# A change to a kernel

A Trainium2 kernel in Tile. Each change is traced through the code before it is run; then its result is given, and at the end why.

## The inputs

From the reference program:

~~~python
D_MODEL = 1024
BATCH = 1
SEQ = 512
DEPTH = 1
DEC_BATCH = 8
DEC_SEQ = 1
PAST_LEN = 1024
PAGE_SIZE = 128
MIX_WIDTH = D_MODEL
NSA_HEADS = 8
NSA_HEAD_DIM = 64
NSA_KV_GROUPS = 2
NSA_REP = NSA_HEADS // NSA_KV_GROUPS
NSA_WIDTH = NSA_HEADS * NSA_HEAD_DIM
CMP_BLOCK = 32
CMP_STRIDE = 16
CMP_RATIO = CMP_BLOCK // CMP_STRIDE
SLC_BLOCK = 64
SLC_TOPN = 16
WINDOW = 512
Q_BLOCK = 64
HGRN_HEADS = 4
HGRN_DK = 128
HGRN_DV = 128
HGRN_WIDTH = HGRN_HEADS * HGRN_DV
HGRN_CHUNK = 16
N_GROUPS = 4
EXPERTS_PER_GROUP = 4
N_EXPERTS = N_GROUPS * EXPERTS_PER_GROUP
EXPERT_TOPK = 2
D_EXPERT = 256
NORM_EPS = 1e-6
KV_COLS = NSA_KV_GROUPS * 2 * NSA_HEAD_DIM
NSA_GATE_COLS = 3 * NSA_HEADS
HGRN_QK_COLS = HGRN_HEADS * HGRN_DK
HGRN_V_COLS = HGRN_HEADS * HGRN_DV
IN_COLS = NSA_WIDTH + 3 * KV_COLS + NSA_GATE_COLS + 2 * HGRN_QK_COLS + 2 * HGRN_V_COLS
kernel_name = 'hymba_nsa_hgrn2_hmoe_step'
~~~

The reference program's inputs, by name, type and shape:

~~~text
x_prompt: float32 [1, 512, 1024]
x_sample: float32 [8, 1, 1024]
c_prompt: float32 [1, 1024]
c_sample: float32 [8, 1024]
cache_cmp_kv: float32 [1, 80, 128, 2, 2, 64]
cache_slc_kv: float32 [1, 80, 128, 2, 2, 64]
cache_win_kv: float32 [1, 8, 512, 2, 2, 64]
state_hgrn: float32 [1, 8, 4, 128, 128]
page_table: int32 [8, 8]
w_ada: float32 [1, 1024, 6144]
b_ada: float32 [1, 6144]
g_pre_mix: float32 [1, 1024]
g_post_mix: float32 [1, 1024]
g_pre_ffn: float32 [1, 1024]
g_post_ffn: float32 [1, 1024]
w_in: float32 [1, 1024, 3352]
w_phi1: float32 [1, 2, 32, 64, 64]
b_phi1: float32 [1, 2, 64]
w_phi2: float32 [1, 2, 64, 64]
g_nsa_out: float32 [1, 512]
hgrn_lb_logits: float32 [2, 512]
g_hgrn_out: float32 [1, 4, 128]
w_out: float32 [1, 1024, 1024]
w_route_group: float32 [1, 1024, 4]
b_route_group: float32 [1, 4]
w_route_expert: float32 [1, 1024, 16]
b_route_expert: float32 [1, 16]
w_exp_gate: float32 [1, 16, 1024, 256]
w_exp_up: float32 [1, 16, 1024, 256]
w_exp_down: float32 [1, 16, 256, 1024]
~~~

## The kernel

This version passes the check below. Parts that the changes do not touch are left out, as marked.

~~~python
import itertools
import math
from contextlib import ExitStack
import numpy as np
import concourse.bass as bass
import concourse.tile as tile
from concourse import mybir
from concourse.masks import make_identity
F32 = mybir.dt.float32
F32R = mybir.dt.float32r
BF = mybir.dt.bfloat16
F16 = mybir.dt.float16
# ... lines 13 to 16 left out
PSUM = bass.MemoryType.PSUM
DRAM = bass.MemoryType.DRAM
D = 1024
T = 520
NP = 512
# ... lines 22 to 54 left out
def body(tc, I, O):
    nc = tc.nc
    es = ExitStack()
    dve, act, pool, pe, sp = nc.vector, nc.scalar, nc.gpsimd, nc.tensor, nc.sync
    def stage():
        return es.enter_context(ExitStack())
    def open_pool(name, bufs, stack, side="left"):
# ... lines 62 to 65 left out
    def ps_t():
        return psp.tile([128, 512], F32, name="pt", bufs=2)
    def ps_o():
        return psp.tile([128, 512], F32, name="po", bufs=1)
    def ps_f():
# ... lines 71 to 73 left out
    def split(src, hi, lo, eng=None):
        act.activation(hi, src, AF.Copy)
        (eng or dve).tensor_tensor(lo, src, hi.bitcast(F32), op=ALU.subtract)
    def en(i):
        return {"d": dve, "p": pool}[ENG[i]]
    def copied(i, dst, src):
        if ENG[i] == "a":
            act.activation(dst, src, AF.Copy)
        else:
            en(i).tensor_copy(dst, src)
    def rsq(pl, ss, scale, out=None):
# ... lines 85 to 89 left out
        dve.tensor_scalar(x, ss, scale, EPS, op0=ALU.mult, op1=ALU.add)
# ... lines 91 to 102 left out
    def rstd(ss):
        act.activation(ss, ss, AF.Sqrt, scale=1.0 / D, bias=epst[0:ss.shape[0]])
# ... lines 105 to 128 left out
    H2 = dr.tile([T, D], F32, name="H2")
    Y = dr.tile([T, D], F32, name="Y")
    X1 = dr.tile([5, 128, D], F32, name="X1")
    MOD = dr.tile([2, 128, 512], F32, name="MOD")
    cT = cst.tile([128, KT, 32], F32, name="cT")
    sp.dma_start(cT, I["cT"])
    ident = cst.tile([128, 128], F32, name="ident")
    make_identity(nc, ident)
# ... lines 137 to 147 left out
    act.activation(sT, cT, AF.Silu)
    def paged(t, j0, n, src):
        with tc.manual_schedule(engines={sp.engine}):
            _, rs = nc.values_load_multi_w_load_instructions(
                ptab[0:1, j0:j0 + n], engines=[sp.engine], min_val=0, max_val=79,
                skip_runtime_bounds_check_because="page table entries are page numbers")
            for p in range(n):
                sp.dma_start(t[:, p], I[src][bass.ds(rs[p], 1)].rearrange("o p f -> p (o f)"))
# ... lines 156 to 169 stand in the diff
        lo, hi = slice(0, 64), slice(64, 128)
        if gq == 0:
            dve.scalar_tensor_tensor(mod[hi], mod[hi], 1.0, bg[hi, 1], op0=ALU.add, op1=ALU.mult)
        elif gq == 1:
            dve.tensor_tensor(mod[lo], mod[lo], bg[lo, 1], op=ALU.mult)
        else:
            dve.scalar_tensor_tensor(mod[lo], mod[lo], 1.0, bg[lo, 1], op0=ALU.add, op1=ALU.mult)
            dve.tensor_tensor(mod[hi], mod[hi], bg[hi, 1], op=ALU.mult)
        if gq:
            sp.dma_start(MOD[gq - 1], mod)
    s_nsa = stage()
    nsa_ = open_pool("nsa_", 1, s_nsa, "right")
    mixT = [None] * 4 + [nsa_.tile([128, T], F32, name=f"mixT{f}") for f in range(4, 8)]
    msn = nsa_.tile([128, 8, 32], F32, name="msn")
# ... lines 184 to 190 stand in the diff
    mslot = [lambda dt, *shp, c=c: mx_.tile([128, *shp], dt, name=f"mh{c}") for c in range(4)]
    s_nb = stage()
    nso = open_pool("nso", 1, s_nb, "right")
    s_h = stage()
    hp = open_pool("hp", 1, s_h, "right")
    C1, C2 = math.sqrt(2.0 / math.pi), 0.044715
    def gelu2(x, u):
        act.activation(u, x, AF.Square)
        dve.tensor_scalar(u, u, C2, 1.0, op0=ALU.mult, op1=ALU.add)
        dve.tensor_tensor(u, u, x, op=ALU.mult)
        act.activation(u, u, AF.Tanh, scale=C1)
# ... lines 202 to 205 left out
    sp.dma_start(w1c, I["wphi"])
    w2c = pc_.tile([64, 2, 64], F32, name="w2c")
    sp.dma_start(w2c, I["wphi2"])
    b1c = pc_.tile([64, 2], F32, name="b1c")
    sp.dma_start(b1c, I["b1"])
    cw = open_pool("cw", 1, s_cw)
    cq = open_pool("cq", 2, s_cw)
    def sample_compress():
# ... lines 214 to 218 left out
        for b in range(8):
# ... lines 220 to 222 left out
            p = (ps_f, ps_o)[b % 2]()
# ... lines 224 to 231 left out
            for k in range(2):
                act.activation(Bs[:, k, :, 0:64].rearrange("p g (b n) -> p g b n", n=8), vw[64:128, k], AF.Copy)
# ... lines 234 to 238 left out
            p2 = ps_t()
# ... lines 240 to 244 left out
            act.activation(KCS[:, b, :], p2[:, 0:64], AF.Copy, scale=0.5)
            act.activation(VCS[pb2:pb2 + 64, b // 2, :], p2[pb2:pb2 + 64, 64:192], AF.Copy, scale=0.5)
# ... lines 247 to 249 left out
    hhi = hp.tile([128, KT, T], F32R, name="hhi")
    hlo = hp.tile([128, KT, T], F32R, name="hlo")
    mod0 = p0.tile([128, 512], F32, name="mod0")
    ssx = p0.tile([128, 5], F32, name="ssx")
    xnT = p0.tile([128, KT, T], F32, name="xnT")
    modT = p0.tile([128, 4, 4, 32], F32, name="modT")
    wr0 = pc_.tile([128, KT, 128], F32, name="wr0")
    junk = p0.tile([128, D], F32, name="junk")
    act.dma_start(ptab, I["pt"])
# ... lines 259 to 264 stand in the diff
        act.dma_start(xin, I["xp"][t] if t < 4 else I["xs"])
        act.activation(junk[:n], xin, AF.Square, accum_out=ssx[:n, t:t + 1])
        r = rsq(p0, ssx[:n, t:t + 1], 1.0 / D)
        dve.tensor_scalar(xin, xin, r, None, op0=ALU.mult)
        for kk in range(2):
            pt = ps_t()
            for k in range(4):
                pe.transpose(pt[:, 128 * k:128 * k + n], xin[:, (4 * kk + k) * 128:(4 * kk + k + 1) * 128], ident[:n, :n])
            src = pt.rearrange("p (k t) -> p k t", k=4)[:, :, 0:n]
            dst = xnT[:, 4 * kk:4 * kk + 4, t * 128:t * 128 + n]
            if kk:
                act.activation(dst, src, AF.Copy)
# ... lines 277 to 282 left out
    was = itertools.cycle([lambda c=c: mslot[c](F32, D) for c in range(4)] + [lambda: p0.tile([128, D], F32, name="wa", bufs=1)] * NWA)
    samples = sample_compress()
    play(ORD_A, x=all_normed(), a=ada(0, lambda: next(was)(), lambda: ps_mm()[:, 0], mod0), s=steps(samples, ORD_A.count("s")))
    act.dma_start(wr0, I["wi"][0])
    wi0 = [mslot[c](F32R, KT, 128) for c in (2, 3)]
    split(wr0, *wi0)
    pt = ps_t()
    for c in range(4):
        pe.transpose(pt[:, 128 * c:128 * c + 128], mod0[:, 128 * c:128 * c + 128], ident)
    act.activation(modT, pt.rearrange("p (c q r) -> p c q r", c=4, q=4), AF.Copy)
    x = xnT[:, :, NP:T]
# ... lines 294 to 297 left out
    split(x, hhi[:, :, NP:T], hlo[:, :, NP:T])
    for k in range(KT):
        sh, g1 = (modT[:, k % 4, q + k // 4, 8:9] for q in (0, 2))
        x = xnT[:, k, 0:NP]
        act.activation(hhi[:, k, 0:NP], x, AF.Identity, scale=g1, bias=sh)
        (pool if k in POOLK else dve).tensor_scalar(x, x, g1, sh, op0=ALU.mult, op1=ALU.add)
        dve.tensor_tensor(hlo[:, k, 0:NP], x, hhi[:, k, 0:NP].bitcast(F32), op=ALU.subtract)
    s0.close()
    wip = open_pool("wip", 2, s_h, "right")
    def proj(ft, q=sp):
        if ft:
            wr = wip.tile([128, KT, 128], F32, name="wr", bufs=1)
            q.dma_start(wr, I["wi"][ft])
# ... lines 311 to 327 left out
    for g in range(2):
        KA.append(nso.tile([128, 2, 32 + 2 * NP], F32R, name=f"ka{g}"))
# ... lines 330 to 333 left out
    SL = [2.0 ** -(h + 1) for h in range(8)]
    GT = nso.tile([128, 4, 3, 8], F32, name="GT")
    gfn = nso.tile([24, 8], F32, name="gfn")
    def nsa_kv(ft):
        br, kind = ft // 2, ft % 2
        o = wip.tile([128, T], F32, name="kvt")
        act.activation(v2(o), proj(ft, act), AF.Copy)
        sp.dma_start(O["kvT"][ft], o)
        if br == 0:
            for par in range(2):
                for g in range(2):
                    src = o[64 * g:64 * g + 64, 0:NP].rearrange("p (n s r) -> p r s n", s=8, r=2)[:, par]
                    pool.tensor_copy(cp[64 * par:64 * par + 64, kind, :, g, :], src)
        elif kind == 0:
            pool.tensor_copy(kvn[:, br - 1], o[:, NP:T])
            for g in range(2):
                a, b = slice(64 * g, 64 * g + 64), slice(64 - 64 * g, 128 - 64 * g)
                src, ks = o[a, 0:NP].rearrange("p (k n) -> p k n", k=4), KS[g]
                act.activation(ks[a, 0, br - 1], src, AF.Copy)
                act.activation(ks[b, 0, br - 1], src, AF.Copy)
                dve.tensor_tensor(ks[a, 1, br - 1], src, ks[a, 0, br - 1].bitcast(F32), op=ALU.subtract)
                dve.tensor_tensor(ks[b, 1, br - 1], src, ks[a, 0, br - 1].bitcast(F32), op=ALU.subtract)
        else:
            pt = ps_t()
            for t in range(4):
                pe.transpose(pt[:, 128 * t:128 * t + 128], o[:, 128 * t:128 * t + 128], ident)
            dve.tensor_copy(VT[:, :, br - 1, :], pt.rearrange("p (t c) -> p t c", t=4))
            pt = ps_t()
            pe.transpose(pt[0:8, 0:128], o[:, NP:T], ident)
            dve.tensor_copy(VN[:, br - 1, :], pt[0:8, 0:128])
    def nsa_q(ft):
        o = wip.tile([128, T], F32, name="kvt")
        act.activation(v2(o), proj(6 + ft, act), AF.Copy, scale=-0.125)
        pool.tensor_copy(qn[:, ft], o[:, NP:T])
        for par in range(2):
            h = 2 * ft + par
            a, b = slice(64 * par, 64 * par + 64), slice(64 - 64 * par, 128 - 64 * par)
            if h % 4 == 0:
                QS.append(nso.tile([128, 4, NP], F32R, name=f"qs{h // 4}"))
            qs = QS[h // 4][:, h % 4]
            act.activation(qs[a], o[a, 0:NP], AF.Copy, scale=1.0 / SL[h])
            dve.scalar_tensor_tensor(qs[b], o[a, 0:NP], 1.0 / SL[h], qs[a].bitcast(F32), op0=ALU.mult, op1=ALU.subtract)
    def nsa_gates():
# ... lines 377 to 379 left out
        act.dma_start(wgr, I["wg"])
# ... lines 381 to 387 left out
        gf = wip.tile([24, T], F32, name="kvt")
        act.activation(v2(gf), p[0:24, :, 0:260], AF.Sigmoid)
        pool.tensor_copy(gfn, gf[:, NP:T])
        pt = ps_t()
        for t in range(4):
            pe.transpose(pt[:, 32 * t:32 * t + 24], gf[:, 128 * t:128 * t + 128], ident[0:24, 0:24])
        dve.tensor_copy(GT, pt[:, 0:128].rearrange("p (t c) -> p t c", t=4)[:, :, 0:24].rearrange("p t (h b) -> p t b h", b=3))
    def prompt_compress():
        pool.memset(Vb, 0.0)
        p = ps_f()
# ... lines 398 to 404 left out
        act.activation(Bs, p4[64:128], AF.Copy)
# ... lines 406 to 410 left out
        p2 = ps_f()
        pe.matmul(p2[0:64, 0:64], w2c[:, 0, :], hid[:, 0], start=True, stop=True)
        kcf = pc_.tile([64, 64], F32, name="kcf")
        act.activation(kcf, p2[0:64, 0:64], AF.Copy, scale=0.5)
        for g in range(2):
            src = kcf[:, 32 * g:32 * g + 32]
            for a in (slice(0, 64), slice(64, 128)):
                act.activation(KC[g][a, 0, :], src, AF.Copy)
# ... lines 419 to 423 left out
        for hh in range(4):
            a = slice(32 * hh, 32 * hh + 32)
# ... lines 426 to 444 left out
    hq = hgo.tile([128, 4, T], F32, name="hq")
    hk = hgo.tile([128, 4, T], F32, name="hk")
    hl = hgo.tile([128, 4, T], F32, name="hl")
    hv = hgo.tile([128, 4, 512], F32, name="hv")
    lbt = sm.tile([128, 6, 4], F32, name="lbt", bufs=1)
    act.dma_start(lbt[:, 0:2, :], I["lb"])
# ... lines 451 to 458 left out
    act.dma_start(gh, I["gh"])
    def hgrn_projections():
        for h in range(4):
# ... lines 462 to 464 left out
            act.activation(v2(hk[:, h]), p, AF.Sigmoid, scale=-1.0)
            dve.tensor_scalar(hl[:, h], hl[:, h], lbt[:, 5, h:h + 1], lbt[:, 4, h:h + 1], op0=ALU.mult, op1=ALU.add)
            pool.tensor_scalar(hk[:, h], hk[:, h], lbt[:, 5, h:h + 1], None, op0=ALU.mult)
        for h in range(4):
            yield
            p = proj(10 + h, act)
            sg = wip.tile([128, T], F32, name="kvt")
            act.activation(v2(sg), p, AF.Sigmoid)
            dve.tensor_tensor(v2(hq[:, h]), v2(sg), p, op=ALU.mult)
        for h in range(4):
            yield
            p = proj(18 + h, act)
            sg = wip.tile([128, T], F32, name="kvt")
# ... lines 478 to 484 stand in the diff
        for h in range(4):
            yield
            o = wip.tile([128, T], F32, name="kvt")
            act.activation(v2(o), proj(22 + h, act), AF.Copy)
            pt = ps_t()
# ... lines 490 to 498 stand in the diff
    sp.dma_start(ts, I["ts"])
    tw = sa.tile([128, 512], F16, name="tw")
    sp.dma_start(tw, I["tw"])
    tcs = sa.tile([128, 64], F32, name="tcs")
    sp.dma_start(tcs, I["tcs"])
    gm = sa.tile([128, 128], F32, name="gm")
    sp.dma_start(gm, I["gm"])
    jj = sa.tile([128, 2, 14], F32, name="jj")
    sp.dma_start(jj, I["jj"])
    s24 = sa.tile([24, 35], F32, name="s24")
    sp.dma_start(s24, I["s24"])
    def sample_attention():
        rg = sa.tile([24, 8, 3], F32, name="rg")
        dve.tensor_tensor(rg, gfn.unsqueeze(2).to_broadcast([24, 8, 3]), s24[:, 32:35].unsqueeze(1).to_broadcast([24, 8, 3]), op=ALU.mult)
        p = ps_t()
# ... lines 514 to 520 left out
        for h in range(8):
            a, d = slice(64 * (h % 2), 64 * (h % 2) + 64), slice(64 * (h // 4), 64 * (h // 4) + 64)
            act.activation(qb[d, :, h], qn[a, h // 2], AF.Copy, scale=-1.0)
        for b in range(8):
            sp.dma_start(VCS[64 * (b % 2) + 63:64 * (b % 2) + 64, b // 2, :], VN[b:b + 1, 0, :])
# ... lines 526 to 530 left out
        for r in range(2):
            p = ps_t()
# ... lines 533 to 546 left out
        p = ps_t()
# ... lines 548 to 560 left out
        for r in range(2):
# ... lines 562 to 568 left out
            for bb in range(4):
                b = 4 * r + bb
                w_ = sa.tile([128, 512], F32, name="wnp", bufs=4)
                sp.dma_start(w_, I["cw"][b, :, 0])
                act.activation(w_[:, 0:1], kvn[:, 1, b:b + 1], AF.Copy)
                WNK.append(w_)
            for bb in range(4):
# ... lines 576 to 580 left out
                sp.dma_start(w_, I["cw"][b, :, 1])
                vnr = sa.tile([1, 128], F32, name="vnr", bufs=1)
                sp.dma_start(vnr, VN[b:b + 1, 1, :])
# ... lines 584 to 586 left out
            P = sa.tile([128, 1025], F32, name="Ps", bufs=1)
            for q in range(2):
                S = ps_t()
                for bb in range(4):
                    pe.matmul(S[32 * bb:32 * bb + 32, :], qb[:, 4 * r + bb, :], SLK[bb][:, 4 * q:4 * q + 4, :], start=True, stop=True)
                dve.tensor_tensor(P[:, 512 * q:512 * q + 512], S, ts[:, 512 * q:512 * q + 512], op=ALU.add)
            W = ps_t()
# ... lines 594 to 596 left out
            blk = P[:, 64:960].rearrange("p (j c) -> p j c", c=64)
            pool.tensor_tensor(blk, blk, pen[:, r].unsqueeze(2).to_broadcast([128, 14, 64]), op=ALU.add)
            pool.tensor_copy(P[:, 1024:1025], sn[:, r])
            m4 = sa.tile([128, 6], F32, name="m4", bufs=2)
            dve.tensor_reduce(m4[:, 0:1], P, axis=AX.X, op=ALU.max)
            Pw = sa.tile([128, 512], F32, name="Pw", bufs=1)
            dve.tensor_tensor_reduce(out=Pw, in0=W, in1=tw, scale=1.0, scalar=-1e30, op0=ALU.add, op1=ALU.max, accum_out=m4[:, 1:2])
            dve.tensor_scalar(m4[:, 0:2], m4[:, 0:2], -1.0, None, op0=ALU.mult)
            act.activation(P, P, AF.Exp, bias=m4[:, 0:1], accum_out=m4[:, 2:3])
# ... lines 606 to 609 left out
            pool.tensor_scalar(P, P, m4[:, 4:5], None, op0=ALU.mult)
            pool.tensor_scalar(Pw, Pw, m4[:, 5:6], None, op0=ALU.mult)
            pool.tensor_copy(pcd[:, r, 0, 63:64], P[:, 1024:1025])
            pool.tensor_copy(pcd[:, r, 1], pcd[:, r, 0])
            blocks = [P[:, 128 * j:128 * j + 128] for j in range(8)] + [Pw[:, 128 * j:128 * j + 128] for j in range(4)]
            blocks.append(pcd[:, r].rearrange("p a b -> p (a b)"))
            po = ps_o()
            for b0 in range(0, 13, 4):
                m = min(4, 13 - b0)
                yield
                pt = ps_t()
                for q in range(m):
                    pe.transpose(pt[:, 128 * q:128 * q + 128], blocks[b0 + q], ident)
                PTs = sa.tile([128, 4, 128], F32, name="PTs", bufs=2)
                act.activation(PTs[:, 0:m], pt[:, 0:128 * m].rearrange("p (b q) -> p b q", b=m), AF.Copy)
                yield
                for q in range(m):
                    j = b0 + q
                    for bb in range(4):
                        b = 4 * r + bb
                        bs = slice(32 * bb, 32 * bb + 32)
# ... lines 631 to 635 left out
                        else:
                            a = slice(64 * (b % 2), 64 * (b % 2) + 64)
                            pe.matmul(o, PTs[a, q, bs], VCS[a, b // 2, :], start=False, stop=True)
            yield
            os_ = sa.tile([128, 128], F32, name="os", bufs=1)
            act.activation(os_, po[:, 0:128], AF.Copy)
            pt = ps_t()
            pe.transpose(pt[:, 0:128], os_, ident)
            pv4 = pt[:, 0:128].rearrange("p (b w) -> p w b", b=4)
            for h in range(8):
                a, d = slice(64 * (h % 2), 64 * (h % 2) + 64), slice(64 * (h // 4), 64 * (h // 4) + 64)
                dve.tensor_copy(msn[a, h // 2, 4 * r:4 * r + 4], pv4[d, h, :])
# ... lines 648 to 654 stand in the diff
    mhs = [m(F32R, 2, NP) for m in mslot]
    mhi, mlo = ([mhs[2 * q + f // 2][:, f % 2] for f in range(4)] for q in range(2))
    s_hm = stage()
    hmx = open_pool("hmx", 1, s_hm)
    act.activation(hl[:, :, 0:NP], hl[:, :, 0:NP], AF.Ln)
    OC = hq[:, :, 0:NP].rearrange("p h (c v) -> p h c v", c=4)
    ssq = hmx.tile([128, 4, 4], F32, name="ssq")
    qj = hmx.tile([128, 4, 4, 4, 32], F32, name="qj")
# ... lines 663 to 669 left out
    def mix(h):
        pt = ps_t()
        for c in range(4):
            pe.transpose(pt[:, 128 * c:128 * c + 128], hl[:, h, 128 * c:128 * c + 128], ident)
        lt = hmx.tile([128, 4, 128], F32, name="lt")
        copied(h, lt, pt.rearrange("p (c d) -> p c d", c=4))
        yield
        pb = ps_t()
# ... lines 678 to 680 left out
        copied(4 + h, B, pb.rearrange("p (c j t) -> p c j t", c=4, j=4))
# ... lines 682 to 684 left out
        en(8 + h).tensor_tensor(dl, B, bm.unsqueeze(3).to_broadcast([128, 4, 4, 32]), op=ALU.subtract)
        sx = sxs[h % 2]
        en(12 + h).tensor_tensor(sx[:, 0], be.unsqueeze(2).to_broadcast([128, 4, 4]), bm, op=ALU.subtract)
        copied(12 + h, sx[:, 1], bm)
        for j in range(3):
            en(12 + h).tensor_tensor(sx[:, 2 + j, :, 0:3 - j], bm[:, :, j + 1:4], bm[:, :, j:j + 1].to_broadcast([128, 4, 3 - j]), op=ALU.subtract)
        copied(12 + h, sx[:, 5, 0, :], be)
        e1 = hmx.tile([128, 4, 4, 32], F32, name="e1")
        act.activation(e1, dl, AF.Exp)
        act.activation(dl, dl, AF.Exp, scale=-1.0)
# ... lines 695 to 698 left out
        q4 = hq[:, h, 0:NP].rearrange("p (c j t) -> p c j t", c=4, j=4)
        k4 = hk[:, h, 0:NP].rearrange("p (c j t) -> p c j t", c=4, j=4)
        en(16 + h).tensor_tensor(diag, q4, e1, op=ALU.mult)
        KM = hmx.tile([128, 4, 4, 32], F32, name="KM")
        en(20 + h).tensor_tensor(KM, k4, dl, op=ALU.mult)
        ks_ = hmx.tile([128, 4, 4, 32], F32, name="kst")
        en(24 + h).tensor_tensor(ks_, KM, bc(sx[:, 0]), op=ALU.mult)
        for j in range(3):
            en(28 + h).tensor_tensor(qj[:, j, :, j + 1:4, :], diag[:, :, j + 1:4, :], bc(sx[:, 2 + j, :, 0:3 - j], 3 - j), op=ALU.mult)
        QE = hmx.tile([128, 4, 4, 32], F32, name="QE")
        en(32 + h).tensor_tensor(QE, diag, bc(sx[:, 1]), op=ALU.mult)
        yield
        pt = ps_t()
        for c in range(4):
            pe.transpose(pt[:, 128 * c:128 * c + 128], ks_[:, c], ident)
        KT_ = hmx.tile([128, 4, 128], F32, name="KTt")
        copied(36 + h, KT_, pt.rearrange("p (c d) -> p c d", c=4))
        pa = ps_t()
# ... lines 717 to 722 left out
        pk = ps_f()
        for c in range(4):
            pe.matmul(pk[:, 128 * c:128 * c + 128], KT_[:, c], hv[:, c, 128 * h:128 * h + 128], start=True, stop=True)
        S = hmx.tile([128, 4, 128], F32, name="S")
        copied(40 + h, S[:, 0], pk[:, 0:128])
        for c in range(1, 4):
            dve.scalar_tensor_tensor(S[:, c], S[:, c - 1], EB[:, c:c + 1], pk[:, 128 * c:128 * c + 128], op0=ALU.mult, op1=ALU.add)
        sp.dma_start(O["ph"][:, h], S[:, 3])
        yield
        po = ps_f()
# ... lines 733 to 737 left out
        copied(44 + h, OC[:, h], po.rearrange("p (c v) -> p c v", c=4))
        sqj = hmx.tile([128, 4, 128], F32, name="dl")
        en(48 + h).tensor_tensor(sqj, OC[:, h], OC[:, h], op=ALU.mult)
        dve.tensor_reduce(ssq[:, h], sqj, axis=AX.X, op=ALU.add)
        rh = rsq(hmx, ssq[:, h], 1.0 / 128)
        if ENG[52 + h] == "a":
            for c in range(4):
                act.activation(OC[:, h, c], OC[:, h, c], AF.Copy, scale=rh[:, c:c + 1])
        else:
            en(52 + h).tensor_tensor(OC[:, h], OC[:, h], rh.unsqueeze(2).to_broadcast([128, 4, 128]), op=ALU.mult)
        yield
        pt = ps_t()
        for c in range(4):
            pe.transpose(pt[:, 128 * c:128 * c + 128], OC[:, h, c, :], ident)
        dve.tensor_tensor(mixT[4 + h][:, 0:NP], pt, mixT[4 + h][:, 0:NP], op=ALU.mult)
        yield
    s_at = stage()
    at = open_pool("at", 1, s_at, "right")
    tb0 = at.tile([128, NP], F32, name="tb0")
    tc0 = at.tile([128, 4, 32], F32, name="tc0")
    slt = at.tile([128, 8], F32, name="slt")
    BIG = 3e34
    pool.iota(tb0, pattern=[[-1, NP]], base=384, channel_multiplier=1, allow_small_or_imprecise_dtypes=True)
    pool.affine_select(out=tb0, in_=tb0, compare_op=ALU.is_ge, fill=BIG, base=384, pattern=[[-1, NP]], channel_multiplier=1)
    pool.iota(tc0, pattern=[[128, 4], [-16, 32]], base=-31, channel_multiplier=1, allow_small_or_imprecise_dtypes=True)
    pool.affine_select(out=tc0, in_=tc0, compare_op=ALU.is_ge, fill=BIG, base=-31, pattern=[[128, 4], [-16, 32]], channel_multiplier=1)
    pool.memset(tc0[:, :, 31:32], BIG)
    for h in range(8):
        pool.memset(slt[:, h:h + 1], SL[h])
    nsl = at.tile([128, 8], F32, name="nsl")
    for h in range(8):
# ... lines 769 to 777 stand in the diff
    hgn = open_pool("hgn", 1, s_at, "right")
    ev = [0]
    def evac(dst, src):
        ev[0] += 1
        if ev[0] % 2:
            act.activation(dst, src, AF.Copy)
        else:
            dve.tensor_copy(dst, src)
    pcT = at.tile([128, 4, 2, 128], F32, name="pcT")
    M = at.tile([128, 2, 4, 2, 8], F32, name="M")
    pc = at.tile([128, 4, 8, 32], F32, name="pc")
    tails = []
    def rows(i):
        N = 256 * (i + 1)
        cuts = ((0, 288), (0, 272, 544), (0, 512, 800), (0, 32, 544, 1056))[i]
        qc = slice(128 * i, 128 * i + 128)
        for h in range(8):
            g = h // 4
            sv = ps_mm().rearrange("p b n -> p (b n)")
            if i == 3:
                sc = ps_t()[:, 0:32]
# ... lines 799 to 810 left out
            P = at.tile([128, 2, 4, 128], F32, name="P", bufs=3)
            jn = at.tile([128, NP], BF, name="jn")
            for br in range(2):
                p = P[:, br, 0:i + 1]
                dve.tensor_tensor_reduce(out=p, in0=sb[:, br], in1=tb0[:, 384 - 128 * i:512].rearrange("p (k n) -> p k n", n=128),
                                         scale=SL[h], scalar=1e31, op0=ALU.add, op1=ALU.min, accum_out=M[:, 0, i, br, h:h + 1])
                if i + h + br == 0:
                    tc.keep_in_program_order(act.preload_act_table_set("natural_log_exp_and_others"))
                act.activation(jn[:, 0:128 * (i + 1)], p.rearrange("p k n -> p (k n)"), AF.Exp, scale=-1.0,
                               bias=M[:, 0, i, br, h:h + 1], accum_out=M[:, 1, i, br, h:h + 1])
            yield
        mc = at.tile([128, 4, 8], F32, name="mc", bufs=2)
# ... lines 823 to 830 left out
        en(56 + i).tensor_tensor(x, x, mc[:, 0].unsqueeze(2).to_broadcast([128, 8, 32]), op=ALU.subtract)
        en(60 + i).tensor_tensor(x, x, slt.unsqueeze(2).to_broadcast([128, 8, 32]), op=ALU.mult)
        dve.tensor_tensor(m, m, r, op=ALU.add)
        dve.tensor_tensor(m, m, nsl.unsqueeze(1).to_broadcast([128, 2, 8]), op=ALU.mult)
        c3 = at.tile([128, 3, 2, 8], F32, name="c3", bufs=2)
        cb_ = at.tile([128, 2, 8], BF, name="cb_", bufs=2)
        for q in range(2):
            dve.tensor_copy(cb_, m)
            dve.tensor_copy(c3[:, q], cb_)
            dve.tensor_tensor(m, m, c3[:, q], op=ALU.subtract)
        dve.tensor_copy(c3[:, 2], m)
        act.activation(x, x, AF.Exp, scale=-1.0)
        tails.append((i, x, mc, c3))
        yield
# ... lines 845 to 853 stand in the diff
        dve.tensor_tensor(mc[:, 3], mc[:, 2], GT[:, i, 0], op=ALU.mult)
        en(64 + i).tensor_tensor(x, x, mc[:, 3].unsqueeze(2).to_broadcast([128, 8, 32]), op=ALU.mult)
        yield
        pt = ps_t()
        for g in range(2):
            pe.transpose(pt[:, 128 * g:128 * g + 128], x[:, 4 * g:4 * g + 4, :], ident)
        copied(68 + i, pcT[:, i], pt[:, 0:256].rearrange("p (g q) -> p g q", g=2))
        yield
    def attn(i):
        qc = slice(128 * i, 128 * i + 128)
        a = slice(32 * i, 32 * i + 6)
        ob = ps_f() if i == 2 else ps_o()
# ... lines 866 to 869 left out
        for g in range(2):
            def scores(n, j):
                S = ps_mm()
                for br in range(2):
                    pe.matmul(S[:, br], AK[a, i - j], AG[a, 8 * br + 4 * g:8 * br + 4 * g + 4], start=True, stop=False)
                    for q in range(2):
                        pe.matmul(S[:, br], KS[g][:, q, br, j], QS[g][:, :, qc], start=False, stop=(q == 1))
                PT = at.tile([128, 2, 4, 128], F32, name="PT", bufs=3)
                S4 = S.rearrange("p b (h q) -> p b h q", h=4)
                for h in range(4):
                    act.activation(PT[:, :, h], S4[:, :, h], AF.Exp, scale=-SL[4 * g + h])
# ... lines 881 to 896 left out
        sqt = at.tile([128, 4, 128], F32, name="sqt", bufs=1)
        act.activation(sqt, ob.rearrange("p (f q) -> p f q", f=4), AF.Square)
        ps = ps_t()
        for f in range(4):
            pe.matmul(ps[:, 0:1], sqt[:, f], ones[:, 0:1], start=(f == 0), stop=(f == 3))
        copied(80 + i, ssn[:, i:i + 1], ps[:, 0:1])
        for f in range(4):
            src = ob[:, 128 * f:128 * f + 128]
            if ENG[76 + i] == "a":
                act.activation(mhi[f][:, qc], src, AF.Copy, scale=gn[:, f:f + 1])
# ... lines 907 to 910 left out
    def hgrn_samples():
        hg = hgn
        S0 = [None] * 4
        def load(r):
            S0[r] = hg.tile([128, 2, 4, 128], F32, name="S0", bufs=2)
            act.dma_start(S0[r], I["s0"][:, 2 * r:2 * r + 2])
        def decay(r):
            f = hsn[:, 0, :, 2 * r:2 * r + 2].rearrange("p h b -> p b h").unsqueeze(3).to_broadcast([128, 2, 4, 128])
            en(84 + r).tensor_tensor(S0[r], S0[r], f, op=ALU.mult)
        load(0)
        load(1)
        tc.keep_in_program_order(act.dma_start(O["sw"], I["cwo"]))
        qm = hg.tile([128, 4, 8, 32], F32, name="qm")
        pool.memset(qm, 0.0)
        diag = bass.AP(tensor=qm.tensor, offset=qm.offset, ap=[list(qm.ap[0]), [256, 4], [33, 8]])
        pool.tensor_copy(diag, hsn[:, 2])
        yield
        sq = hg.tile([128, 4, 8], F32, name="sqs")
        act.activation(sq, msn[:, 0:4, 0:8], AF.Square)
        ps = ps_t()
        for f in range(4):
            pe.matmul(ps[:, 0:8], ones, sq[:, f], start=(f == 0), stop=(f == 3))
        r8 = rsq(hg, ps[:, 0:8], 1.0 / 512)
        for f in range(4):
            dve.scalar_tensor_tensor(msn[:, f, 0:8], msn[:, f, 0:8], gn[:, f:f + 1], r8, op0=ALU.mult, op1=ALU.mult)
        yield
# ... lines 937 to 946 stand in the diff
                b = 2 * r + bb
# ... lines 948 to 962 stand in the diff
            po = ps_t()
            for bb in range(2):
                for h in range(4):
                    pe.matmul(po[32 * h:32 * h + 32, 0:128], qm[:, h, 2 * r + bb], S0[r][:, bb, h], start=(bb == 0), stop=(bb == 1))
            if r == 0:
                act.activation(osn, po[:, 0:128], AF.Copy)
            else:
# ... lines 970 to 973 left out
        ss1 = hg.tile([128, 1], F32, name="ss1")
        sq = hg.tile([128, 128], F32, name="sq")
        act.activation(sq, osn, AF.Square, accum_out=ss1)
        r1 = rsq(hg, ss1, 1.0 / 128)
        dve.tensor_scalar(osn, osn, r1, None, op0=ALU.mult)
        yield
        pt = ps_t()
        pe.transpose(pt[:, 0:128], osn, ident)
        for h in range(4):
            dve.tensor_tensor(msn[:, 4 + h, 0:8], pt[:, 32 * h:32 * h + 8], hsn[:, 3, h], op=ALU.mult)
    mx4, hs = [mix(h) for h in range(4)], hgrn_samples()
    def all_rows():
        for i in range(4):
            yield from rows(i)
    def all_tails():
        for i in range(4):
            yield from tail(*tails[i])
    rs, ts_ = all_rows(), all_tails()
    with tc.manual_schedule(engines={pe.engine}):
# ... lines 993 to 1002 left out
        slot = [lambda dt, c=c: wpa.tile([128, D], dt, name=f"ewr{c}") for c in range(6)]
        hslot = [lambda dt, c=c: wpa.tile([128, D], dt, name=f"ewh{c}") for c in range(4)]
        high = [h(F32R) for h in hslot]
        mh2 = [wpa.tile([128, D], F32R, name=f"mhh{c}") for c in range(4)]
# ... lines 1007 to 1009 left out
        def load_wout(s_):
            c = len(raw)
            raw.append(slot[s_](F32))
            sp.dma_start(raw[c], I["wo"][c // 4, KKS[c % 4]])
# ... lines 1014 to 1017 left out
        def wout_half(hf, wh, wl):
            for q, kk in enumerate(KKS):
                c = 4 * hf + q
                lo = slot[(4, 5, 0, 1, 8, 9, 2, 3)[c]](F32R)
                split(raw[c], high[c], lo, en(93 + c))
# ... lines 1023 to 1025 left out
        def first_half():
# ... lines 1027 to 1031 left out
            for h in range(4):
                split(mixT[4 + h][:, 0:NP], mhh[h], mlh[h], en(101 + h))
# ... lines 1034 to 1039 left out
    xslot = [lambda dt, t=t: res.tile([128, D], dt, name=f"x1{t}") for t in range(5)]
    x1 = [x(F32)[:128 if t < 4 else 8] for t, x in enumerate(xslot)]
    gslot = lambda dt: res.tile([128, D], dt, name="GF")
# ... lines 1043 to 1061 left out
    high += [res.tile([128, D], F32R, name=f"ewi{c}") for c in range(4)]
    slot += [lambda dt, c=c: res.tile([128, D], dt, name=f"ewr{c}") for c in range(6, 10)]
# ... lines 1064 to 1067 left out
    def load_next():
        k = len(loaded)
        loaded.append(ring[k](F32))
        sp.dma_start(loaded[k], I["ew"][k // 6, k % 6])
    load_next()
    act.dma_start(kon, I["kon"])
    act.dma_start(kpos, I["kpos"])
    tri = res.tile([128, 128], BF, name="tri")
    pool.affine_select(out=tri, in_=ones, compare_op=ALU.is_gt, fill=0.0, base=0, pattern=[[1, 128]], channel_multiplier=-1)
    onb = res.tile([128, 128], BF, name="onb")
# ... lines 1078 to 1093 left out
    def wout(hf, t, wh, wl):
# ... lines 1095 to 1103 left out
        act.activation(m, pm[:, 1], AF.Copy)
        dve.scalar_tensor_tensor(m, pm[:, 0], rn[:, t:t + 1], m, op0=ALU.mult, op1=ALU.add)
    def wout_samples(hf, wh, wl):
        ps = ps_f()
# ... lines 1108 to 1114 left out
        act.activation(sns, ps, AF.Copy)
        ps = ps_f()
        pe.matmul(ps[0:32], sel, sns, start=True, stop=True)
        act.activation(x1[4][:, 512 * hf:512 * hf + 512], ps[0:8], AF.Copy)
# ... lines 1119 to 1124 left out
        row = pl.tile([8, 2, 512], F32, name="row", **kw)
# ... lines 1126 to 1128 left out
    act.dma_start(wrt, I["wrt"])
    brt = aft.tile([128, 20], F32, name="brt")
    act.dma_start(brt, I["brt"])
    sel20 = aft.tile([128, 20], F32, name="sel20")
    act.dma_start(sel20, I["sel20"])
# ... lines 1134 to 1136 left out
    def router(src, n, w):
        hT = aft.tile([128, KT, 128], F32, name="hT", bufs=2)
        for kk in range(2):
            pt = ps_t()
            for k in range(4):
                pe.transpose(pt[:, 128 * k:128 * k + n], src[:, (4 * kk + k) * 128:(4 * kk + k + 1) * 128], ident[:n, :n])
# ... lines 1143 to 1154 left out
    def router_weights():
# ... lines 1156 to 1160 left out
        for kk in range(2):
            pt = ps_t()
            for k in range(4):
                pe.transpose(pt[:, 128 * k:128 * k + 128], GB[:, kk, 128 * k:128 * k + 128], ident)
            dve.tensor_copy(bT[:, 4 * kk:4 * kk + 4], pt.rearrange("p (k t) -> p k t", k=4)[:, :, 0])
        dve.tensor_tensor(wrb, wrt, bT.unsqueeze(2).to_broadcast([128, KT, 32]), op=ALU.mult)
    def after(t, n, A, B, C, cw):
        fast = dve if t == 3 else pool
        m = x1[t]
        xr = aft.tile([128, D], F32, name="xr", bufs=2)[:n]
        sp.dma_start(xr, I["xp"][t] if t < 4 else I["xs"])
        mg, tg = (aft.tile([128, D], F32, name=nm, bufs=2)[:n] for nm in ("mg", "tg"))
        ss = aft.tile([128, 4], F32, name="ssa", bufs=2)[:n]
        A = A()
        for hf in range(2):
            c = slice(512 * hf, 512 * hf + 512)
            act.activation(tg[:, c], m[:, c], AF.Square, accum_out=ss[:, hf:hf + 1])
            (dve if t == 3 and hf else pool).tensor_tensor(mg[:, c], m[:, c], A[:, hf], op=ALU.mult)
        dve.tensor_scalar(ss[:, 0:1], ss[:, 0:1], 1.0 / D, EPS, op0=ALU.mult, op1=ALU.add)
        act.activation(ss[:, 1:2], ss[:, 1:2], AF.Sqrt, scale=1.0 / D, bias=ss[:, 0:1])
        dve.reciprocal(ss[:, 1:2], ss[:, 1:2])
        for hf in range(2):
            c = slice(512 * hf, 512 * hf + 512)
            dve.scalar_tensor_tensor(m[:, c], mg[:, c], ss[:, 1:2], xr[:, c], op0=ALU.mult, op1=ALU.add)
        sp.dma_start(X1[t, 0:n], m)
# ... lines 1186 to 1192 left out
        sp.dma_start(H2[128 * t:128 * t + n], mg)
    def all_after():
        yield from after(4, 8, *(lambda g=g, j=j: srow(aft, g, j, bufs=1) for g, j in ((0, 0), (1, 0), (0, 1))), cW[0:8, 1])
        yield
        for t in range(4):
            yield from after(t, 128, lambda: GA, lambda: GB, lambda: GC, cW[:, 0])
# ... lines 1199 to 1212 left out
    raws, parts, at, used = {}, {}, {}, set()
    free, left = list(range(RING - SHIFT)), list(range(RING - SHIFT, RING))
    def load_upto(n):
        while st.load < n and free:
# ... lines 1217 to 1219 left out
            else:
                raws[i] = s_, ring[s_](F32)
                sp.dma_start(raws[i][1], source(i // 6)(i % 6))
            st.load += 1
    def split_upto(n, lo_on=lambda c: pool if c in LOP else dve):
        while st.cutup < n:
# ... lines 1226 to 1228 left out
            at[i] = left.pop(0)
            parts[i] = high[i % HI], ring[at[i]](F32R)
# ... lines 1231 to 1234 left out
    def source(w):
        if w >= EARLY:
            return lambda c: I["ew"][bass.ds(at_place[w - EARLY], 1), c].rearrange("o p f -> (o p) f")
        return lambda c: I["ew"][w, c]
# ... lines 1239 to 1245 left out
    XG = [wp.tile([128, D], F32, name=f"XG{q}") for q in range(NXG)]
    wslot += [lambda dt, c=c: wp.tile([128, D], dt, name=f"ewt{c}") for c in range(RING - 20)]
    high += [wp.tile([128, D], F32R, name=f"ewj{c}") for c in range(HI - 8)]
# ... lines 1249 to 1257 left out
    C = small("C", 4, 4, dt=BF)
# ... lines 1259 to 1327 left out
    def placed_slots(pl, rank, p0, p1, g_, w_):
# ... lines 1329 to 1332 left out
        for m, n, c in ((0, 16, slice(0, 1)), (1, 48, slice(1, 4))):
# ... lines 1334 to 1338 left out
            out.append(act.activation(oT, ps[0:n, CAP * m:CAP * m + CAP], AF.Copy))
# ... lines 1340 to 1357 left out
    def blank(q):
        act.activation(XG[q].rearrange("p (a b) -> p a b", a=4), zero.unsqueeze(1).to_broadcast([128, 4, 256]), AF.Copy)
# ... lines 1360 to 1368 left out
    pw = ps_t()
# ... lines 1370 to 1382 left out
    with tc.manual_schedule(engines={sp.engine}):
        _, at_place = nc.values_load_multi_w_load_instructions(
            who[0:1, EARLY:NEXP], engines=[sp.engine], min_val=0, max_val=NEXP - 1,
# ... lines 1386 to 1390 left out
    def fetch(gix):
        xg = XG[st.fetch % NXG][0:CAP]
        st.fetch += 1
        pool.indirect_dma_start(out=xg, out_offset=None, in_=H2,
                                in_offset=bass.IndirectOffsetOnAxis(ap=gix, axis=0),
                                bounds_check=T - 1, oob_is_err=False)
        fetched.append(xg)
    def entry():
# ... lines 1399 to 1401 left out
        for kk in range(2):
            pt = ps_t()
            for k in range(4):
                pe.transpose(pt[:, 128 * k:128 * k + CAP], xg[:, (4 * kk + k) * 128:(4 * kk + k + 1) * 128], ident[0:CAP, 0:CAP])
            p3 = pt.rearrange("p (k t) -> p k t", k=4)[:, :, 0:CAP]
            ks = slice(4 * kk, 4 * kk + 4)
# ... lines 1408 to 1423 left out
        pt = ps_t()
# ... lines 1425 to 1608 left out
def layout(i):
# ... lines 1610 to 1618 left out
    bg = np.zeros((3, 4, 32, 2, 512), np.float32)
# ... lines 1620 to 1637 left out
    dm = np.zeros((128, 8), np.float32)
# ... lines 1639 to 1733 left out
~~~

## The check

Each version is built for the chip and then run in the instruction-level simulator with its race detector on. The run must end, and the outputs must be finite and agree with the reference within bounds. A version can fail by a data race, a semaphore race, a deadlock, NaN or inf, wrong values, a read of memory that it has not written, or a refusal by the build. The simulator fills memory that was never written with NaN and refuses most reads of bytes that still belong to an earlier tile. Tile gives a tile its slot at its first write; tiles of one tag take their slots in the order in which the code first writes them, while other ready work may be reordered; a deadlock over slots is found when the kernel is built.

## Change 1, to the kernel above

~~~diff
--- before.py
+++ after.py
@@ -156,14 +156,20 @@
     def ada(gq, tiles, ps_1, mod):
         p = ps_1()
         for k in range(KT):
+            if gq:
+                w2 = tiles()
+                sp.dma_start(w2, I["wa"][gq, k].rearrange("j p n -> p j n"))
             for j in range(2):
-                wa = tiles()
-                sp.dma_start(wa, I["wa"][gq, k, j])
+                if gq:
+                    wa = w2[:, j]
+                else:
+                    wa = tiles()
+                    sp.dma_start(wa, I["wa"][gq, k, j])
                 for q in range(2):
                     r = slice(64 * j + 32 * q, 64 * j + 32 * q + 32)
                     pe.matmul(p[r, :], sT[:, k, :], wa[:, 512 * q:512 * q + 512], start=(k == 0), stop=(k == KT - 1))
             yield
-        bg = tiles().rearrange("p (a b) -> p a b", a=2)
+        bg = (tiles()[:, 0] if gq else tiles()).rearrange("p (a b) -> p a b", a=2)
         sp.dma_start(bg, I["bg"][gq])
         mod = bg[:, 0] if mod is None else mod
         dve.tensor_tensor(mod, p, bg[:, 0], op=ALU.add)
@@ -184,7 +190,9 @@
     gn = nsa_.tile([128, 4], F32, name="gn")
     ssn = nsa_.tile([128, 4], F32, name="ssn")
     hsn = nsa_.tile([128, 4, 4, 8], F32, name="hsn")
-    hvs = nsa_.tile([8, 512], F32, name="hvs")
+    hvs = nsa_.tile([128, 4, 32], F32, name="hvs")
+    dm = nsa_.tile([128, 8], F32, name="dm")
+    hkp = nsa_.tile([128, 4, 32], F32, name="hkp")
     KCS = nsa_.tile([128, 8, 64], F32, name="KCS")
     VCS = nsa_.tile([128, 4, 128], F32, name="VCS")
     mx_ = open_pool("mx", 1, s_nsa, "right")
@@ -259,6 +267,9 @@
     act.dma_start(sel, I["sel"])
     act.dma_start(gn, I["gn"])
     pool.memset(msn, 0.0)
+    act.dma_start(dm, I["dm"])
+    pool.memset(hvs, 0.0)
+    pool.memset(hkp, 0.0)
     def normed(t):
         n = 128 if t < 4 else 8
         xin = p0.tile([128, D], F32, name="xin", bufs=3)[:n]
@@ -478,7 +489,7 @@
             act.activation(v2(sg), p, AF.Sigmoid)
             dve.scalar_tensor_tensor(v2(mixT[4 + h]), p, gh[:, h:h + 1], v2(sg), op0=ALU.mult, op1=ALU.mult)
         pool.tensor_copy(hsn[:, 0], hl[:, :, NP:T])
-        pool.tensor_copy(hsn[:, 1], hk[:, :, NP:T])
+        pool.tensor_copy(hkp[:, :, 0:8], hk[:, :, NP:T])
         pool.tensor_copy(hsn[:, 2], hq[:, :, NP:T])
         for h in range(4):
             pool.tensor_copy(hsn[:, 3, h], mixT[4 + h][:, NP:T])
@@ -490,9 +501,7 @@
             for t in range(4):
                 pe.transpose(pt[:, 128 * t:128 * t + 128], o[:, 128 * t:128 * t + 128], ident)
             dve.tensor_copy(hv[:, :, 128 * h:128 * h + 128], pt.rearrange("p (t c) -> p t c", t=4))
-            pt = ps_t()
-            pe.transpose(pt[0:8, 0:128], o[:, NP:T], ident)
-            dve.tensor_copy(hvs[:, 128 * h:128 * h + 128], pt[0:8, 0:128])
+            pool.tensor_copy(hvs[:, h, 0:8], o[:, NP:T])
     s_sa = stage()
     sa = open_pool("sa", 1, s_sa)
     ts = sa.tile([128, 1024], F16, name="ts")
@@ -648,7 +657,7 @@
     wap = open_pool("wap", 1, s_sa)
     def modulations():
         for gq in (1, 2):
-            yield from ada(gq, lambda: wap.tile([128, D], F32, name="wa", bufs=3), ps_f, None)
+            yield from ada(gq, lambda: wap.tile([128, 2, D], F32, name="wa", bufs=2), ps_f, None)
     play(ORD_C, h=hgrn_projections(), s=sample_attention(), a=modulations())
     s_sa.close()
     s_h.close()
@@ -769,9 +778,9 @@
         pool.memset(nsl[:, h:h + 1], -1.0 / SL[h])
     akf = at.tile([128, 4, 128], F32, name="akf")
     act.dma_start(akf, I["ak"])
-    AK = at.tile([128, 4, 128], BF, name="AK")
+    AK = at.tile([128, 4, 128], F32R, name="AK")
     dve.tensor_copy(AK, akf)
-    AG = at.tile([128, 16, 128], BF, name="AG")
+    AG = at.tile([128, 16, 128], F32R, name="AG")
     agf = at.tile([128, 128], F32, name="agf")
     act.dma_start(agf, I["ag"])
     dve.tensor_copy(AG, agf.unsqueeze(1).to_broadcast([128, 16, 128]))
@@ -845,9 +854,9 @@
     def tail(i, x, mc, c3):
         pt = ps_t()
         pe.transpose(pt[0:48, 0:128], c3.rearrange("p a b h -> p (a b h)"), ident)
-        cb = at.tile([48, 128], BF, name="cb", bufs=2)
+        cb = at.tile([48, 128], F32R, name="cb", bufs=2)
         copied(72 + i, cb, pt[0:48, 0:128])
-        act.dma_start(AG[32 * i + 3:32 * i + 6], cb)
+        act.dma_start(AG[32 * i + 3:32 * i + 6].bitcast(F32), cb.bitcast(F32))
         dve.tensor_reduce(mc[:, 1], x, axis=AX.X, op=ALU.add)
         dve.tensor_scalar(mc[:, 1], mc[:, 1], 1e-30, None, op0=ALU.max)
         dve.reciprocal(mc[:, 2], mc[:, 1])
@@ -937,10 +946,10 @@
         decay(0)
         decay(1)
         pt = ps_t()
-        for h in range(4):
-            pe.transpose(pt[0:8, 128 * h:128 * h + 128], hsn[:, 1, h], ident)
-        kTs = hg.tile([8, 512], F32, name="kTs")
-        copied(92, kTs, pt[0:8, :])
+        pe.transpose(pt[:, 0:128], hkp, ident)
+        pe.transpose(pt[:, 128:256], hvs, ident)
+        kvs_ = hg.tile([128, 2, 128], F32, name="kTs")
+        copied(92, kvs_, pt[:, 0:256].rearrange("p (a b) -> p a b", a=2))
         osn = hg.tile([128, 128], F32, name="osn")
         for r in range(4):
             for bb in range(2):
@@ -948,15 +957,15 @@
                 yield
                 if r > 1 and bb == 0:
                     decay(r)
-                vmb = hg.tile([8, 512], F32, name="vmb", bufs=2)
+                vmb = hg.tile([128, 128], F32, name="vmb", bufs=2)
                 if ENG[88 + r] == "a":
-                    act.activation(vmb, hvs, AF.Copy, scale=ident[0:8, b:b + 1])
+                    act.activation(vmb, kvs_[:, 1], AF.Copy, scale=dm[:, b:b + 1])
                 else:
-                    en(88 + r).tensor_scalar(vmb, hvs, ident[0:8, b:b + 1], None, op0=ALU.mult)
+                    en(88 + r).tensor_scalar(vmb, kvs_[:, 1], dm[:, b:b + 1], None, op0=ALU.mult)
                 pv_ = ps_t()
                 for h in range(4):
-                    c = slice(128 * h, 128 * h + 128)
-                    pe.matmul(pv_[:, c], kTs[:, c], vmb[:, c], start=True, stop=True)
+                    a = slice(32 * h, 32 * h + 8)
+                    pe.matmul(pv_[:, 128 * h:128 * h + 128], kvs_[a, 0], vmb[a], start=True, stop=True)
                 dve.tensor_tensor(S0[r][:, bb], S0[r][:, bb], pv_.rearrange("p (h v) -> p h v", h=4), op=ALU.add)
             act.dma_start(O["sh"][:, 2 * r:2 * r + 2], S0[r])
             yield
~~~

### Trace

1. The diff, hunk by hunk.
- `ada`: for `gq` 1 and 2, one DMA per `k` fills a tile `w2`, `wa = w2[:, j]`, and `bg` is `tiles()[:, 0]`. Touches tag "wa" in `wap`.
- `hvs` goes from [8, 512] to [128, 4, 32]; new `dm` [128, 8] and `hkp` [128, 4, 32] in `nsa_`.
- DMA of `I["dm"]` into `dm`; GpSimd memsets of `hvs` and `hkp`.
- The sample keys go to `hkp[:, :, 0:8]` instead of `hsn[:, 1]`.
- The per-head transpose and PSUM copy for `hvs` become `pool.tensor_copy(hvs[:, h, 0:8], o[:, NP:T])`.
- Tag "wa" in `wap`: [128, 2, D] with `bufs=2`, formerly [128, D] with `bufs=3`.
- `AK` and `AG` change from BF to F32R.
- `cb` changes to F32R; its DMA into `AG` uses F32 views.
- `hgrn_samples`: two transposes into one "pt" tile, `kvs_` [128, 2, 128].
- `vmb` becomes [128, 128], masked by `dm`; four matmuls read partitions `32*h : 32*h+8` and write `pv_`.

2. Tag "wa", slots. For gq=1: k=0 takes one slot, k=1 the other, k=2 needs the slot of k=0, freed after its four matmuls (j, q in 0..1), which depend only on the DMA and `p`. k=7 follows the same pattern. `bg` is the ninth tile and becomes `mod` (`mod = bg[:, 0] if mod is None`); it is held until `sp.dma_start(MOD[gq - 1], mod)`. Can gq=2 starve? Its k=0 tile needs only the slot of gq=1's k=7, and its k=1 tile needs `bg`, whose readers depend on gq=1 work alone. Every release rests on earlier-written work, so two slots form no cycle within the tag.

3. Shapes in `ada`. `I["wa"][gq, k]` has dims (j, p, n); rearranged to (p, j, n) it is [128, 2, 1024], equal to `w2`. The rearrangement is on the DRAM side with 4096-byte runs. `tiles()[:, 0]` is [128, 1024], rearranged to [128, 2, 512] as before. Half `[:, 1]` of that tile stays unwritten; `bg` and `mod` address only half 0. For gq=0 both conditionals take the old branch.

4. Space during `ORD_C`. "wa" goes from 3 × 4096 = 12288 to 2 × 8192 = 16384 bytes a partition, +4096. `nsa_` loses 2048 (`hvs`) and gains 512 + 32 + 512 = 1056, net −992. Growth is about 3 KiB; the total cannot be formed from the printed lines.

5. Writers of `hvs`, `hkp`, `dm`. The memsets cover all 128 columns; the copies overwrite columns 0:8 of each head. Source `hk[:, :, NP:T]` is [128, 4, 8], source `o[:, NP:T]` is [128, 8], all SBUF and so legal for GpSimd. Tile tracks memset, copy and the later transposes as accesses of the same tiles. The removed block takes with it one "pt" allocation and PE and DVE reads of `o`; `o` (tag "kvt") is now also released by the GpSimd copy, which waits on the `act.activation` that wrote it. `dm` is filled by DMA before its first read; `layout` prints `dm = np.zeros((128, 8), np.float32)`, and the lines that fill it are left out. `hsn[:, 1]` is no longer written; its one printed reader, the old transpose, is removed, and `decay`, `diag` and the last multiply read indices 0, 2 and 3.

6. `AK`, `AG`, `cb`. Space in `at`: `AK` 1024 → 2048, `AG` 4096 → 8192, `cb` 2 × 256 → 2 × 512, together +5632 bytes. `kTs` 2048 → 1024 and `vmb` 4096 → 1024 return 4096 in `hgn`, and `nsa_` returns 992: net +544 bytes. Is the DMA into `AG` a cast on the ACT queue? The Trainium skill, "DMA: Bandwidth & Descriptors", states that a float32r destination always casts and that casts belong to GpSimd. Both sides carry `.bitcast(F32)`, so it is a plain copy: 48 × 128 elements into 3 × 16 × 128, 6144 each. The matmul `AK[a, i - j]`, `AG[a, ...]` has both operands F32R, with the same slice `a = slice(32 * i, 32 * i + 6)`. On how the build treats an F32R operand partly written through an F32 view, the Trainium skill does not say; the point stays open.

7. The two transposes. `hkp` [128, 4·32] transposes to `pt[:, 0:128]`: partition `32*h + b` holds the key of head h, sample b, and zeros for b ≥ 8. `hvs` goes to `pt[:, 128:256]` likewise. Both read all 128 partitions, so they use the whole array and run in PE queue order; both overwrite, and nothing accumulates on them. `copied(92, ...)` reads exactly columns 0:256, all written. `vmb` reads all of `kvs_[:, 1]`, finite thanks to the memsets.

8. The four matmuls. `pv_ = ps_t()` is one [128, 512] fp32 tile: 2048 bytes a partition, one bank. First trip, r=0, bb=0:
- h=0: operands at partitions 0:8, output `pv_[:, 0:128]`
- h=1: partitions 32:40, output `pv_[:, 128:256]`
- h=2: partitions 64:72, output `pv_[:, 256:384]`
- h=3: partitions 96:104, output `pv_[:, 384:512]`

`kvs_[a, 0]` is [8, 128], so each output spans all four quadrants. Trips b=4 and b=7 repeat these addresses in whichever "pt" slot they get. In value, the sum over eight rows of key times masked value gives the old outer product, if `dm` selects row b of each group of 32.

9. Are these four writes ordered? The Trainium skill, "TensorE: Matmul & The Clock Gate", states that the row tile follows the operands' start partition and that matmuls in distinct row groups run concurrently, starting a few nanoseconds apart. The starts 0, 32, 64, 96 are four different row tiles. The old code read `kTs[:, c]` and `vmb[:, c]` at partitions 0:8 each time, one row tile, where queue order sufficed. The Trainium skill, "PSUM — Partial Sum Buffer", states that different row tiles cannot access the same bank at once, that software must synchronise them, and that disjoint columns of one bank and quadrant still collide. Tile gives two TensorE instructions queue order only. The loop body holds `a = slice(...)` and the matmul and nothing else; the operands are complete before h=0, so h=1 has nothing to wait on. The matmuls h=0 and h=1 write the same bank and quadrants from row tiles 0 and 32 unordered, already at b=0.

10. Remaining reads. `dve.tensor_tensor(S0[r][:, bb], ..., pv_...)` has one PSUM input and waits for all four writes. The `po` group reads `qm` and `S0` on 128 partitions, unchanged.

11. Weighing. Space (step 4) and the F32R view (step 6) are possible build refusals that the printed lines do not establish. The bank conflict of step 9 is present on every schedule, eight times over, and is fully shown. The forecast is a PSUM bank conflict among the `pv_` matmuls, first met between h=0 and h=1 at b=0.

Verdict before the run: it fails with a data race (chance of passing: 14 in 100).

### Result

The version failed with a data race.

~~~text
PsumBankConflict: PSUM bank conflict (core 0): PE WRITE(pt_4368) and the earlier PE WRITE(pt_4368) both use PSUM bank 0, partitions 0-31, and nothing orders them: the earlier instruction is PE instruction #2023 and engine PE is only synchronized with PE instructions through #2016. PSUM collision: two Tensor Engine matmuls from different row tiles (stationary operands at SBUF partitions 0 and 32, tiling mode 32x128) write the same PSUM bank quadrant (partitions 0-127 and 0-127) without ordering. The PE array runs different row tiles of one tiling mode concurrently; on trn2 this is NRT error 1004 (PSUM_COLLISION) at 4 or more fp32 columns per matmul and silently wrong sums at 1-2 columns.
Prior Instruction I-4369 :  PE Matmult wait:S[Activation_49]>=265 out=[dt.float32@pt_4368_set:[[512, 128], [1, 128]]] in=[dt.float32@vmb_4366_set:[[128, 8], [1, 128]], dt.float32@kTs_4282_set:[[256, 8], [1, 128]]] start_tensor_calc=True stop_tensor_calc=True tile_size=(32, 128) tile_position=(0, 0) 
Current Instruction I-4370 :  PE Matmult out=[dt.float32@pt_4368_set+128:[[512, 128], [1, 128]]] in=[dt.float32@vmb_4366_set+4096:[[128, 8], [1, 128]], dt.float32@kTs_4282_set+8192:[[256, 8], [1, 128]]] start_tensor_calc=True stop_tensor_calc=True tile_size=(32, 128) tile_position=(32, 0) 
~~~

## Trying a fix

Step 9 found this fault: I-4369 and I-4370 are the h=0 and h=1 matmuls, row tiles 0 and 32, both writing pt_4368. A repair must keep row tiles in separate PSUM tiles; grouping both samples of one head does so without SBUF.

~~~diff
--- before.py
+++ after.py
@@ -953,4 +953,5 @@
         osn = hg.tile([128, 128], F32, name="osn")
         for r in range(4):
+            vms = []
             for bb in range(2):
                 b = 2 * r + bb
@@ -963,9 +964,11 @@
                 else:
                     en(88 + r).tensor_scalar(vmb, kvs_[:, 1], dm[:, b:b + 1], None, op0=ALU.mult)
+                vms.append(vmb)
+            for h in range(4):
+                a = slice(32 * h, 32 * h + 8)
                 pv_ = ps_t()
-                for h in range(4):
-                    a = slice(32 * h, 32 * h + 8)
-                    pe.matmul(pv_[:, 128 * h:128 * h + 128], kvs_[a, 0], vmb[a], start=True, stop=True)
-                dve.tensor_tensor(S0[r][:, bb], S0[r][:, bb], pv_.rearrange("p (h v) -> p h v", h=4), op=ALU.add)
+                for bb in range(2):
+                    pe.matmul(pv_[:, 128 * bb:128 * bb + 128], kvs_[a, 0], vms[bb][a], start=True, stop=True)
+                dve.tensor_tensor(S0[r][:, :, h], S0[r][:, :, h], pv_[:, 0:256].rearrange("p (b v) -> p b v", b=2), op=ALU.add)
             act.dma_start(O["sh"][:, 2 * r:2 * r + 2], S0[r])
             yield
~~~

Each pv_ tile now has one row tile as its only writer, and a reused "pt" slot waits for the DVE add that read its former tile. Both vmb tiles of a pair stay live, which bufs=2 allows; yields and SBUF space are unchanged. Four "pt" tiles follow in a row, each released by an earlier-written add, so no slot cycle arises. Remaining risks are the left-out filling of dm and F32R values in attn; the build already succeeded. Chance of passing: 85 in 100.

The patched version passed the check.

The run confirms that the build accepts the patched version, that the race detector finds no conflict and that the outputs agree; the patched version was not run on a chip. It cures the fault: the row tiles write separate "pt" tiles, and the heads stay at partitions 32*h. It adds waits: both masked samples are needed before the second matmul of h=0, and h=2 needs a released "pt" slot. The word "must" in the try is too strict: a wait between matmuls of different row tiles, or operands kept on one row tile, would also meet the rule.

## Why change 1 failed

The rule that decides the case comes from the Trainium skill, "PSUM — Partial Sum Buffer": different row tiles must not access one bank at once, and software has to synchronise them. Before the change, `kTs[:, c]` and `vmb[:, c]` lay on partitions 0:8, one row tile, so queue order sufficed. A chip would be harmed: the page reports error 1004 for such writes at four or more fp32 columns per matmul, and these write 128.

The trace in hindsight. Steps 8 and 9 decided it. One detail of step 5 is false: the removed `dve.tensor_copy` read `pt`, not `o`, so the removed block's only read of `o` was the PE transpose; the verdict does not rest on it. Step 2 says that the `ada` matmuls depend only on the DMA and `p`, but they also read `sT`; that tile is written earlier, so the conclusion of the step holds. The space doubts of steps 4 and 6 are settled, since the version was built and ran. The build also bears out step 2, as a deadlock over the two "wa" slots would have been found there. The patched version keeps `AK`, `AG` and `cb` as F32R with the `.bitcast(F32)` DMA, and it passed, so the F32R doubt of step 6 is settled for the build and for values within the bounds. It also masks with `dm`, so the filling of `dm` on left-out lines, on which steps 5 and 8 rested, gives outputs that agree. The message does not give the trip; b=0 is likely, as the first trip in the code.

To carry over. When a change moves small-K matmul operands from column slices to partition slices starting at 0, 32, 64 or 96, check whether their outputs share a PSUM bank and quadrant. Queue order does not separate different row tiles of one tiling mode, even when they write disjoint columns.
